# SSM table preparation: in-place complex product for the B tables, paired direct-term matmuls in one PSUM bank, and a queue for the T-table stores

A Trainium2 kernel in Tile, reviewed for correctness before it was run.

## The reference

~~~python
import math
import jax, jax.numpy as jnp
from jax import lax
import numpy as np
D_MODEL = 1024
BATCH = 1
SEQ = 512
DEPTH = 2
N_MIXERS = 2
N_HEADS = 16
HEAD_DIM = D_MODEL // N_HEADS
Q_BLOCK = 128
SSM_GROUP = 16
N_GROUPS = D_MODEL // SSM_GROUP
STATE = 64
D_FF = ((8 * D_MODEL // 3 + 127) // 128) * 128
CONV_W = 3
N_ATTN = (DEPTH + 1) // 2
N_SSM = DEPTH // 2
EPS = 1e-6
DT_MIN = 1e-3
DT_MAX = 1e-1
kernel_name = "hybrid_stickbreak_s5_convffn_adaln"
def rms_norm(x, g):
    xf = x.astype(jnp.float32)
    y = xf * lax.rsqrt(jnp.mean(xf * xf, axis=-1, keepdims=True) + EPS)
    return (y * g.astype(jnp.float32)).astype(x.dtype)
def modulate(h, shift, scale):
    return h * (1 + scale[:, None, :]) + shift[:, None, :]
def stick_breaking_attention(h, w_qkv, w_o):
    b, s, d = h.shape
    q, k, v = jnp.split(h @ w_qkv, 3, axis=-1)
    to_heads = lambda t: t.reshape(b, s, N_HEADS, HEAD_DIM).transpose(0, 2, 1, 3)
    q, k, v = to_heads(q), to_heads(k), to_heads(v)
    kf = k.astype(jnp.float32)
    vf = v.astype(jnp.float32)
    n_blk = s // Q_BLOCK
    qb = q.reshape(b, N_HEADS, n_blk, Q_BLOCK, HEAD_DIM).transpose(2, 0, 1, 3, 4)
    key_pos = jnp.arange(s)
    scale = HEAD_DIM ** -0.5
    def block(args):
        q_blk, blk_idx = args
        q_pos = blk_idx * Q_BLOCK + jnp.arange(Q_BLOCK)
        z = jnp.einsum('bhqd,bhkd->bhqk', q_blk.astype(jnp.float32), kf) * scale
        mask = key_pos[None, :] < q_pos[:, None]
        log_beta = jax.nn.log_sigmoid(z)
        log_1mb = jnp.where(mask, jax.nn.log_sigmoid(-z), 0.0)
        suffix = lax.cumsum(log_1mb, axis=3, reverse=True) - log_1mb
        w = jnp.where(mask, jnp.exp(log_beta + suffix), 0.0)
        o = jnp.einsum('bhqk,bhkd->bhqd', w, vf)
        return o.astype(h.dtype)
    o = lax.map(block, (qb, jnp.arange(n_blk)))
    o = o.transpose(1, 0, 3, 2, 4).reshape(b, s, d)
    return o @ w_o
def s5_ssm(h, w_in, a_re, a_im, log_dt, b_re, b_im, c_re, c_im, d_skip, w_glu, b_glu, w_o):
    b, s, d = h.shape
    u = h @ w_in
    uf = u.astype(jnp.float32)
    ug = uf.reshape(b, s, N_GROUPS, SSM_GROUP)
    lam = lax.complex(a_re.astype(jnp.float32), a_im.astype(jnp.float32))
    dt = jnp.exp(log_dt.astype(jnp.float32))[:, None]
    lam_bar = jnp.exp(lam * dt)
    b_mat = lax.complex(b_re.astype(jnp.float32), b_im.astype(jnp.float32))
    b_bar = ((lam_bar - 1) / lam)[..., None] * b_mat
    bu = jnp.einsum('gph,bsgh->bsgp', b_bar, ug.astype(jnp.complex64))
    a_seq = jnp.broadcast_to(lam_bar, (1, s, N_GROUPS, STATE))
    def combine(e1, e2):
        a1, x1 = e1
        a2, x2 = e2
        return a2 * a1, a2 * x1 + x2
    _, states = lax.associative_scan(combine, (a_seq, bu), axis=1)
    c_mat = lax.complex(c_re.astype(jnp.float32), c_im.astype(jnp.float32))
    y = jnp.einsum('ghp,bsgp->bsgh', c_mat, states).real.reshape(b, s, d)
    y = (y + d_skip.astype(jnp.float32) * uf).astype(h.dtype)
    z = jax.nn.gelu(y)
    g = z * jax.nn.sigmoid(z @ w_glu + b_glu)
    return g @ w_o
def conv_ffn(h, w_up, conv_w, conv_b, w_down):
    up = h @ w_up
    up = lax.conv_general_dilated(
        up, conv_w[:, None, :], window_strides=(1,), padding=[(CONV_W - 1, 0)],
        dimension_numbers=('NWC', 'WIO', 'NWC'), feature_group_count=2 * D_FF) + conv_b
    gate, val = jnp.split(up, 2, axis=-1)
    return (jax.nn.silu(gate) * val) @ w_down
def setup_inputs(seed: int = 0) -> dict:
    key = jax.random.key(seed)
    ks = iter(jax.random.split(key, 40))
    nrm = lambda shape, std: jax.random.normal(next(ks), shape, jnp.float32) * std
    D, G, P, H, F = D_MODEL, N_GROUPS, STATE, SSM_GROUP, D_FF
    n_idx = jnp.arange(P, dtype=jnp.float32)
    inp = {}
    inp["x"] = nrm((BATCH, SEQ, D), 1.0)
    inp["c"] = nrm((BATCH, D), 1.0)
    inp["norm_mix"] = 1.0 + nrm((DEPTH, D), 0.02)
    inp["norm_ffn"] = 1.0 + nrm((DEPTH, D), 0.02)
    inp["w_mod"] = nrm((DEPTH, D, 6 * D), 0.5 * D ** -0.5)
    inp["b_mod"] = nrm((DEPTH, 6 * D), 0.02)
    inp["w_qkv"] = nrm((N_ATTN, D, 3 * D), D ** -0.5)
    inp["w_o_attn"] = nrm((N_ATTN, D, D), D ** -0.5)
    inp["w_in_ssm"] = nrm((N_SSM, D, D), D ** -0.5)
    inp["a_re"] = -0.5 + nrm((N_SSM, G, P), 0.01)
    inp["a_im"] = math.pi * n_idx + nrm((N_SSM, G, P), 0.01)
    inp["log_dt"] = jax.random.uniform(next(ks), (N_SSM, G), jnp.float32,
                                       math.log(DT_MIN), math.log(DT_MAX))
    inp["b_re"] = nrm((N_SSM, G, P, H), (2 * H) ** -0.5)
    inp["b_im"] = nrm((N_SSM, G, P, H), (2 * H) ** -0.5)
    inp["c_re"] = nrm((N_SSM, G, H, P), (2 * P) ** -0.5 * 4.0)
    inp["c_im"] = nrm((N_SSM, G, H, P), (2 * P) ** -0.5 * 4.0)
    inp["d_skip"] = nrm((N_SSM, D), 1.0)
    inp["w_glu"] = nrm((N_SSM, D, D), D ** -0.5)
    inp["b_glu"] = nrm((N_SSM, D), 0.02)
    inp["w_o_ssm"] = nrm((N_SSM, D, D), D ** -0.5)
    inp["w_up"] = nrm((DEPTH, D, 2 * F), D ** -0.5)
    inp["conv_w"] = nrm((DEPTH, CONV_W, 2 * F), CONV_W ** -0.5)
    inp["conv_b"] = nrm((DEPTH, 2 * F), 0.02)
    inp["w_down"] = nrm((DEPTH, F, D), F ** -0.5)
    inp["norm_out"] = 1.0 + nrm((D,), 0.02)
    inp["w_fin"] = nrm((D, 2 * D), 0.5 * D ** -0.5)
    inp["b_fin"] = nrm((2 * D,), 0.02)
    return inp
def reference(x, c, norm_mix, norm_ffn, w_mod, b_mod, w_qkv, w_o_attn, w_in_ssm,
              a_re, a_im, log_dt, b_re, b_im, c_re, c_im, d_skip, w_glu, b_glu, w_o_ssm,
              w_up, conv_w, conv_b, w_down, norm_out, w_fin, b_fin):
    c_act = jax.nn.silu(c)
    for i in range(DEPTH):
        mod = c_act @ w_mod[i] + b_mod[i]
        sh1, sc1, g1, sh2, sc2, g2 = jnp.split(mod, 6, axis=-1)
        h = modulate(rms_norm(x, norm_mix[i]), sh1, sc1)
        j = i // N_MIXERS
        if i % N_MIXERS == 0:
            y = stick_breaking_attention(h, w_qkv[j], w_o_attn[j])
        else:
            y = s5_ssm(h, w_in_ssm[j], a_re[j], a_im[j], log_dt[j], b_re[j], b_im[j],
                       c_re[j], c_im[j], d_skip[j], w_glu[j], b_glu[j], w_o_ssm[j])
        x = x + g1[:, None, :] * y
        h = modulate(rms_norm(x, norm_ffn[i]), sh2, sc2)
        x = x + g2[:, None, :] * conv_ffn(h, w_up[i], conv_w[i], conv_b[i], w_down[i])
    fin = c_act @ w_fin + b_fin
    sh, sc = jnp.split(fin, 2, axis=-1)
    return modulate(rms_norm(x, norm_out), sh, sc)
_drawn_inputs = setup_inputs
def setup_inputs(seed=0):
    import zlib
    import numpy as np
    out = dict(_drawn_inputs(seed))
    spreads = {}
    factors = {'norm_mix': 8.0,
     'norm_ffn': 7.087,
     'a_re': 64.0,
     'b_im': 2.688,
     'c_im': 2.677,
     'b_glu': 64.0,
     'conv_b': 7.45,
     'norm_out': 8.333,
     'b_re': 2.978,
     'c_re': 2.949,
     'b_fin': 2.902}
    for name, (base, spread) in spreads.items():
        noise = np.random.default_rng([zlib.crc32(name.encode()), seed]).standard_normal(out[name].shape)
        drawn = base * np.exp(spread * noise) if base else spread * noise
        out[name] = __import__('jax').numpy.asarray(drawn.astype(out[name].dtype))
    for name, factor in factors.items():
        out[name] = (out[name] * factor).astype(out[name].dtype)
    return out
~~~

## The kernel before

This version passed the check below.

Parts that the change does not touch are left out, as marked.

~~~python
import math
from contextlib import ExitStack, contextmanager
from itertools import count
import concourse.bass as bass
import concourse.tile as tile
from concourse import mybir
F32 = mybir.dt.float32
F32R = mybir.dt.float32r
BF16 = mybir.dt.bfloat16
I32 = mybir.dt.int32
AF = mybir.ActivationFunctionType
ALU = mybir.AluOpType
PSUM = bass.MemoryType.PSUM
DRAM = bass.MemoryType.DRAM
P = 128
T = 512
D = 1024
KD = D // P
F = 2816
NF = F // P
NH = 16
HD = 64
NG = 64
NPAIR = NG // 2
GROUPS = (8, 8, 6)
CH = 8
NC = T // CH
EPS = 1e-6
NW = 5
STATK = 0
STATN = 2
HEADK = 5
HEADS = 1
HEADW = (9, 10, 11, 12)
UPRE = 12
NACC = 6
NIDLE = (5, 2, 5)
USTG = (6, 7)
BGU = 2
PACE = 6.0
NHOLD = 2
APIN = 7
FILL = (7, 8, 13, 16)
FILL0 = (8, 10, 12, 14)
FILL7 = (6, 9, 12, 15)
TST = (0, 2, 3)
FINK = 4
FINV = (0, 2, 3, 6)
FINP = slice(0, 192), slice(192, 384)
FINT = 1
FORD = (0, 1, 2, 3, 4, 5, 7, 6)
NGLU = 5
NU = 4
NPRE = 3
KPRE = 5
NWT = 6
TAIL = 3
QK = 'kq'
BGA = 3
ZM = ((1, 0), (1, 1), (3, 0), (3, 1))
TAUX = 7
CACT = (0, 4)
_COLS = [("c0", KD), ("norm_mix", 2 * KD), ("norm_ffn", 2 * KD), ("b_mod", 96), ("norm_out", KD),
         ("b_fin", 16), ("b_glu", KD), ("conv_w", 2 * 3 * 2 * NF), ("conv_b", 2 * 2 * NF),
         ("d_skip", KD), ("log_dt", NPAIR), ("a_re", NPAIR), ("a_im", NPAIR)]
_OFF = {}
# ... lines 67 to 70 left out
NSMALL = _n
NMOD = _OFF["conv_w"]
OUT_SHAPE = (2, D * T // 2)
# ... lines 74 to 76 left out
def _trunk(ctx, tc, I, out, tap):
    nc = tc.nc
    V, S, G, PE, SP = nc.vector, nc.scalar, nc.gpsimd, nc.tensor, nc.sync
    def pool(name, bufs=1, **kw):
        return ctx.enter_context(tc.tile_pool(name=name, bufs=bufs, **kw))
# ... lines 82 to 91 left out
    def bank(p=None, name="ps"):
        p = p or mm
        return p.tile([P, 512], F32, tag="b", name=name)
    x = [xp.tile([P, T], F32, tag=f"x{k}", name=f"x{k}") for k in range(KD)]
    small = cp.tile([P, NSMALL], F32, tag="small", name="small")
    consts = cp.tile([P, 272], F32, tag="consts", name="consts")
    gctx = ExitStack()
    gvp = gctx.enter_context(tc.tile_pool(name="gemv", bufs=1, side="right"))
    cact = gvp.tile([P, D], F32, tag="cact", name="cact")
    crow = wp.tile([P, D], F32, tag="wraw", bufs=3, name="crow")[0:1, :]
    SP.dma_start(crow, I["c"])
    crows = wp.tile([P, D], F32, tag="wraw", bufs=3, name="crows")
# ... lines 104 to 108 left out
    ones = cp.tile([P, P], F32, tag="ones", name="ones")
    V.memset(ones, 1.0)
    V.memset(crows, 0.0)
    epst = cp.tile([P, 1], F32, tag="epst", name="epst")
    V.memset(epst, EPS)
    maskb = cp.tile([P, T], BF16, tag="maskb", name="maskb")
    def sm(name, i=0, n=KD):
        o = _OFF[name] + i
        return small[:, o:o + n]
# ... lines 118 to 123 left out
    def load_w(src, n=D, name="w", own=None, lined=False):
        raw = wp.tile([P, D], F32, tag="wraw", bufs=3, name=name + "_r")
# ... lines 126 to 133 left out
        if own:
            wh, wl = (own.tile([P, D], F32R, tag=name + g, name=name + g) for g in ("_h", "_l"))
        else:
            wh = wp.tile([P, D], F32R, tag="wH", bufs=NW, name=name + "_h")
            wl = wp.tile([P, D], F32R, tag="wL", bufs=NW, name=name + "_l")
# ... lines 139 to 150 left out
    def head_w(srcs, nm):
        hx = ExitStack()
        own = hx.enter_context(tc.tile_pool(name=f"hw{nm}", bufs=1, side="right", reuse_waits="tile"))
# ... lines 154 to 158 left out
    raw = cp.tile([P, 112], F32, tag="modraw", name="modraw")
    mod = cp.tile([P, 112], F32, tag="mod", name="mod")
    G.memset(raw, 0.0)
    def gemv_step(col, pinned=True, w=None, load=True, lined=False, queue=SP, hold=ExitStack):
        if w is None:
            third = pin.get("third")
            if third and next(third[1]) % 3 == 2:
                w = third[0].tile([P, D], F32, tag="wg3", bufs=1, name=f"wg{col}")
            else:
                w = gvp.tile([P, D], F32, tag="wg", bufs=2, name=f"wg{col}")
# ... lines 169 to 195 left out
    def scale_of(name, l, base):
        a = cp.tile([P, KD], F32, tag=f"A{name}{l}", name=f"A{name}{l}")
        V.scalar_tensor_tensor(a, mod[:, base:base + KD], 1.0, sm(name, l * KD), ALU.add, ALU.mult)
        return a
    HALF = (slice(0, T // 2), slice(T // 2, T))
    FULL = slice(0, T)
    def new_acc():
        return np_.tile([P, T], F32, tag="acc", bufs=1, name="acc")
    def acc_sq(acc, k, cr=FULL):
        if k == 0:
            S.activation(acc[:, cr], x[0][:, cr], AF.Square)
        else:
            sq = np_.tile([P, T], F32, tag="sq", bufs=2, name="sq")
            pin["sq"] = S.activation(sq[:, cr], x[k][:, cr], AF.Square)
            V.tensor_tensor(acc[:, cr], acc[:, cr], sq[:, cr], ALU.add)
    def rstd_new(acc):
        dg = np_.tile([P, T], F32, tag="dg", bufs=1, name="dg")
        return dict(acc=acc, ps=bank(aux, "stat"), dg=dg, bc=dg)
    def sqrt_table():
        warm = np_.tile([P, 64], F32, tag="warm", bufs=1, name="warm")[:, 0:1]
        tc.keep_in_program_order(S.activation(warm, ones[:, 0:1], AF.Abs_reciprocal_sqrt))
    def rstd_y(R, cr, pinned=False, more=(), between=lambda: None, ahead=False, w=1):
# ... lines 218 to 227 left out
        v, y, t = (np_.tile([P, 4 * w], F32, tag=g, bufs=2, name=g)[:, :t1 - t0] for g, w in (("nv", 1), ("ny", 4), ("ntm", 1)))
# ... lines 229 to 234 left out
    def rstd_stat(R, cr, pinned=False):
# ... lines 236 to 239 left out
        t = np_.tile([P, T], F32, tag="sq", bufs=2, name="ntw")[:, :cr.stop - cr.start]
# ... lines 241 to 244 left out
    def new_h():
        hh = [hp_.tile([P, T], F32R, tag=f"hH{k}", name=f"hH{k}") for k in range(KD)]
        hl = [hp_.tile([P, T], F32R, tag=f"hL{k}", name=f"hL{k}") for k in range(KD)]
# ... lines 248 to 250 left out
    def norm_tile(h, k, bc, a, b, cr=FULL, pinned=False, first=None, mid=None):
        n = cr.stop - cr.start
        t = np_.tile([P, T], F32, tag="nt1", bufs=2, name="nt1")[:, :n]
        u = np_.tile([P, T], F32, tag="nt2", bufs=1, name="nt2")[:, :n]
# ... lines 255 to 304 left out
    def out_proj(wsrc, rhs, gcol, acc2, nm, tail=TAIL, perm=False, n=D, after=lambda: None, part=(), last=None, head=None, getw=None, step=lambda: None, early={}):
# ... lines 306 to 308 left out
        getw = getw or (lambda mt: early[mt] if mt in early else load_w(wsrc(mt), n=n, name=f"{nm}{mt}"))
        def cols(ap, cr):
            return half_cols(ap, cr) if perm and cr != FULL else ap[:, cr]
        def run(ps, w, cr, mid={}, k0=0, pinned=False):
# ... lines 313 to 341 left out
        R = rstd_new(acc2)
# ... lines 343 to 360 left out
    def ffn(l, R, prep=None, last=None, hook=lambda: None):
# ... lines 362 to 365 left out
        with ExitStack() as fc:
            fp = fc.enter_context(tc.tile_pool(name=f"ffn{l}", bufs=1, reuse_waits="tile"))
# ... lines 368 to 382 left out
            def conv(i, s, ps):
                mt = s * NF + i
                ca = fp.tile([P, T], F32, tag=f"ca{s}", bufs=2, name=f"ca{s}")
# ... lines 386 to 392 left out
            def unit_out(i, j, pss, nxt=lambda: None):
                cg = conv(i, 0, pss[0])
                nxt()
                m = bank(aux if i < 2 else mm, "gm") if prep else fp.tile([P, T], F32, tag="gm", bufs=1, name="gm")
# ... lines 397 to 401 left out
                gh = fp.tile([P, T], F32R, tag=f"gH{j}", name=f"gH{i}")
                gl = fp.tile([P, T], F32R, tag=f"gL{j}", name=f"gL{i}")
# ... lines 404 to 415 left out
            for gi, gn in enumerate(GROUPS):
# ... lines 417 to 420 left out
                if gi == 0:
# ... lines 422 to 430 left out
                    warm = np_.tile([P, 64], F32, tag="warm", bufs=1, name="warms")[:, 0:1]
# ... lines 432 to 466 left out
    def attention(acc, sq7):
        with ExitStack() as av_, ExitStack() as ac:
            vp = av_.enter_context(tc.tile_pool(name="attnv", bufs=1, reuse_waits="tile"))
            otile = lambda i, nm: vp.tile([P, T], F32, tag=f"o{i}", name=nm)
            wgs = vp.tile([P, 4, D], F32, tag="vn", name="wgs")
# ... lines 472 to 478 left out
            a = cp.tile([P, KD], F32, tag="Amix0", name="Amix0")
            def loads(k):
                for v in (1, 0):
                    wload(v, k)
                raw = wp.tile([P, D], F32, tag="wraw", bufs=3, name=f"wv{k}_r")
# ... lines 484 to 486 left out
            def high(k):
                w = [wp.tile([P, D], F32R, tag=f"w{g.upper()}", bufs=NW, name=f"wv{k}_{g}") for g in "hl"]
# ... lines 489 to 508 left out
            R = rstd_new(acc)
            R["bc"] = {0: bank(aux, "rbc"), T // 2: bank(name="rbc")}
            rb = np_.tile([P, T], F32, tag="sq", bufs=2, name="rb")
            raw0 = wp.tile([P, D], F32, tag="wraw", bufs=3, name="wv0_r")
# ... lines 513 to 515 left out
            wv0 = [wp.tile([P, D], F32R, tag=f"w{g.upper()}", bufs=NW, name=f"wv0_{g}") for g in "hl"]
# ... lines 517 to 538 left out
            nt = np_.tile([P, T], F32, tag="nt1", bufs=2, name="nt1_0")
            af = np_.tile([P, T], F32, tag="nt2", bufs=1, name="nt2_0")
# ... lines 541 to 556 left out
            HI, LO = ((0, 0), (0, 1)), ((1, 0),)
# ... lines 558 to 606 left out
            vn = vp.tile([P, 4, D], F32, tag="vn", name="vn")
# ... lines 608 to 615 left out
            warm = np_.tile([P, 64], F32, tag="warm", bufs=1, name="warm")[:, 0:1]
            pe_pin(S.activation(warm, ones[:, 0:1], AF.Sigmoid))
            ap = ac.enter_context(tc.tile_pool(name="attn", bufs=1, reuse_waits="tile"))
            pin["third"] = ap, count()
            kz = [[ap.tile([P, T], F32R, tag=f"kz{b}{h2}", name=f"kz{b}{h2}") for h2 in range(2)] for b in range(2)]
# ... lines 621 to 645 left out
            def proj(pr, todo=None):
# ... lines 647 to 656 left out
                def evict(s, ps):
                    lo, hi = slice(0, HD), slice(HD, P)
                    if s:
                        kl = kz[pr % 2]
                        st = [ap.tile([P, T], F32R, tag=g, bufs=2, name=f"{g}{pr}") for g in ("kA", "kB")]
                    else:
                        st = [np_.tile([P, T], F32, tag=g, bufs=2, name=f"q_{g}{pr}").bitcast(F32R) for g in ("sq", "nt1")]
# ... lines 664 to 675 left out
            def z_row(pr, i, order=free):
# ... lines 677 to 688 left out
                for h2 in range(2):
                    om = ap.tile([P, n], F32, tag=f"om{i}", bufs=2, name="om")
# ... lines 691 to 694 left out
            def t_grp(pr, gi, order=free):
                js = ((0,), (1,), (2, 3))[gi]
                for h2 in range(2):
# ... lines 698 to 703 left out
                    t = ap.tile([P, T], F32, tag="wT", bufs=NWT, name="wT")
# ... lines 705 to 707 left out
            def av(pr, js, order=free):
                if 0 in js:
                    po[pr] = bank(name=f"o{pr}")
                for j in js:
                    for h2 in range(2):
                        src = wT[pr, h2, min(j, 2)]
                        src = src[:, 256:384] if j == 3 else src[:, :T - j * P]
                        hd = (2 * pr + h2) * HD
                        pe_pin(PE.matmul(po[pr][h2 * HD:(h2 + 1) * HD, j * P:], vn[:, j, hd:hd + HD], src, start=j == 0, stop=j == 3))
                if 3 in js and pr >= 6:
                    S.activation(oh[pr], po[pr], AF.Copy)
                    V.tensor_tensor(ol[pr], po[pr], oh[pr].bitcast(F32), ALU.subtract)
                elif 3 in js:
                    o = otile(pr, f"oT{pr}")
                    order("S", lambda: S.activation(o, po[pr], AF.Copy))
                    tap(f"o{pr}", o)
                    oT[pr] = o
            def window(pr, units, fill=FILL, hooks={}):
                n, done = len(units), 0
                pv = pr - 1
                for st, share in enumerate(fill):
# ... lines 729 to 800 left out
            def o_tiles(k):
                oh[k], ol[k] = (hp_.tile([P, T], F32R, tag=f"h{g}{k}", name=f"o{g}{k}") for g in "HL")
            def o_split(k, order=follow):
                o_tiles(k)
                order("S", lambda: S.activation(oh[k], oT[k], AF.Copy))
                order("V", lambda: V.tensor_tensor(ol[k], oT[k], oh[k].bitcast(F32), ALU.subtract))
            def out_w(mt):
                part.append([load_w(wsrc(mt), name=f"wo{mt}", lined=True), None])
            def out_w2():
                out_w(1)
# ... lines 811 to 814 left out
            def wo_unit(mt, k):
                if not k:
                    part[mt][1] = bank(name=f"wo{mt}")
                if oh[k] is None:
                    o_split(k)
# ... lines 820 to 832 left out
            R = out_proj(wsrc, list(zip(oh, ol)), mcol(0, 2, 0), acc2, "wo", part=[(w, ps, 7) for w, ps in part], early=early,
                         head=([up_src(0, q, s) for q in range(2) for s in range(2)], "upo"))
        return R
    sB = dram.tile([8, P, 2, 512], F32, tag="sB", name="sB")
    sC = dram.tile([8, P, 8, P], F32, tag="sC", name="sC")
    sT = dram.tile([8, P, 8, P], F32, tag="sT", name="sT")
    sR = dram.tile([8, P, 2, 256], F32, tag="sR", name="sR")
    sL = dram.tile([2, 8, NPAIR * P], F32, tag="sL", name="sL")
    decay = cp.tile([P, NPAIR], F32, tag="decay", name="decay")
    def ssm_prep(fc):
        pp = fc.enter_context(tc.tile_pool(name="prep", bufs=1, reuse_waits="tile"))
        E = G
        def cmul(orr, oi, ar, ai, br, bi, t1, t2, e=E):
            e.tensor_tensor(t1, ar, br, ALU.mult)
            e.tensor_tensor(t2, ai, bi, ALU.mult)
            e.tensor_tensor(orr, t1, t2, ALU.subtract)
            e.tensor_tensor(t1, ar, bi, ALU.mult)
            e.tensor_tensor(t2, ai, br, ALU.mult)
            e.tensor_tensor(oi, t1, t2, ALU.add)
        def bcast(ap, n):
            return ap.rearrange("p (q o) -> p q o", o=1).to_broadcast([P, ap.shape[1], n])
        def gen():
            pw = pp.tile([P, 2, 9, NPAIR], F32, tag="pw", name="pw")
            npi = pp.tile([P, 9, NPAIR], F32, tag="npi", name="npi")
            fr, fi = (pp.tile([P, NPAIR], F32, tag=g, name=g) for g in ("fr", "fi"))
            tc1 = ExitStack()
            pt_ = tc1.enter_context(tc.tile_pool(name="prept", bufs=1, reuse_waits="tile"))
            def v32(tag, n=NPAIR, dt=F32):
                return pt_.tile([P, n], dt, tag=tag, name=tag)
            def expo(dst, src):
                xx, k, r, p = (v32(f"e{q}") for q in range(4))
                ki = v32("eki", dt=I32)
                MAGIC = 12582912.0
                V.tensor_scalar(xx, src, -87.0, 88.0, ALU.max, ALU.min)
                V.tensor_scalar(k, xx, 1.4426950408889634, MAGIC, ALU.mult, ALU.add)
                V.tensor_scalar(k, k, MAGIC, None, ALU.subtract)
                V.scalar_tensor_tensor(r, k, -0.693145751953125, xx, ALU.mult, ALU.add)
                V.scalar_tensor_tensor(r, k, -1.4286068203094173e-06, r, ALU.mult, ALU.add)
                cs = [1 / 5040, 1 / 720, 1 / 120, 1 / 24, 1 / 6, 0.5, 1.0]
                V.tensor_scalar(p, r, cs[0], None, ALU.mult)
                for c in cs[1:]:
                    V.scalar_tensor_tensor(p, p, c, r, ALU.add, ALU.mult)
                V.tensor_scalar(k, k, 8388608.0, 127.0 * 8388608.0, ALU.mult, ALU.add)
                V.tensor_copy(ki, k)
                V.scalar_tensor_tensor(dst, p, 1.0, ki.bitcast(F32), ALU.add, ALU.mult)
            are, aim = sm("a_re", 0, NPAIR), sm("a_im", 0, NPAIR)
            dt, mag, ph = v32("dt"), v32("mag"), v32("ph")
            expo(dt, sm("log_dt", 0, NPAIR))
            V.tensor_tensor(ph, are, dt, ALU.mult)
            expo(mag, ph)
# ... lines 883 to 885 left out
            NA = 9
            an, k, co, si = (pt_.tile([P, NA, NPAIR], F32, tag=g, name=g) for g in ("an", "sk", "co", "si"))
            for q in range(NA):
                V.tensor_scalar(an[:, q, :], ph, float(1 << q), None, ALU.mult)
            MAGIC = 12582912.0
            V.tensor_scalar(k, an, 0.15915494309189535, MAGIC, ALU.mult, ALU.add)
            V.tensor_scalar(k, k, MAGIC, None, ALU.subtract)
            for c in (-6.28125, -0.0019350051879882812, -3.019916050561233e-07):
                V.scalar_tensor_tensor(an, k, c, an, ALU.mult, ALU.add)
# ... lines 895 to 901 left out
            for q in range(4):
                for ri, u in enumerate((co, si)):
                    V.tensor_tensor(pw[:, ri, 1 << q, :], mag, u[:, q, :], ALU.mult)
                if q < 3:
                    V.tensor_tensor(mag, mag, mag, ALU.mult)
            V.tensor_copy(decay, mag)
            tmp, tmp2 = (pt_.tile([P, 3, NPAIR], F32, tag=g, name=g) for g in ("c1", "c2"))
            for n, base in ((1, 2), (3, 4)):
                m0, m1 = (pw[:, ri, base:base + 1, :].to_broadcast([P, n, NPAIR]) for ri in range(2))
                cmul(pw[:, 0, base + 1:base + 1 + n, :], pw[:, 1, base + 1:base + 1 + n, :], pw[:, 0, 1:1 + n, :], pw[:, 1, 1:1 + n, :], m0, m1, tmp[:, :n, :], tmp2[:, :n, :])
            E.tensor_scalar(npi, pw[:, 1], -1.0, 0.0, ALU.mult, ALU.add)
            den, lr, t1, t2 = v32("den"), v32("lr"), v32("ft1"), v32("ft2")
            V.tensor_scalar(lr, pw[:, 0, 1, :], 1.0, None, ALU.subtract)
            li = pw[:, 1, 1, :]
            V.tensor_tensor(t1, are, are, ALU.mult)
            V.tensor_tensor(t2, aim, aim, ALU.mult)
            V.tensor_tensor(den, t1, t2, ALU.add)
            V.reciprocal(den, den)
            V.tensor_tensor(t1, lr, are, ALU.mult)
            V.tensor_tensor(t2, li, aim, ALU.mult)
            V.tensor_tensor(fr, t1, t2, ALU.add)
            V.tensor_tensor(fr, fr, den, ALU.mult)
            V.tensor_tensor(t1, li, are, ALU.mult)
            V.tensor_tensor(t2, lr, aim, ALU.mult)
            V.tensor_tensor(fi, t1, t2, ALU.subtract)
            V.tensor_tensor(fi, fi, den, ALU.mult)
            yield
            yield
            lf = pt_.tile([P, 2, 8, NPAIR], F32, tag="lf", name="lf")
            lt1, lt2 = (pt_.tile([P, 8, NPAIR], F32, tag=g, name=g) for g in ("lt1", "lt2"))
            f0, f1 = (f.rearrange("p (o q) -> p o q", o=1).to_broadcast([P, 8, NPAIR]) for f in (fr, fi))
            cmul(lf[:, 0, ::-1, :], lf[:, 1, ::-1, :], pw[:, 0, :8, :], pw[:, 1, :8, :], f0, f1, lt1, lt2)
            yield
            yield
            def lf_out():
                pt = bank(aux, "ptl")
                for m in range(4):
                    pe_pin(PE.transpose(pt[:, m * P:(m + 1) * P], lf[:, m // 2, m % 2 * 4:m % 2 * 4 + 4, :].rearrange("p a q -> p (a q)"), ident))
                lt = pt_.tile([P, 4, P], F32, tag="lt", name="lt")
                S.activation(lt.rearrange("p m n -> p (m n)"), pt, AF.Copy)
                SP.dma_start(sL.rearrange("r (s a) (q n) -> (a q) (r s) n", s=2, n=P), lt)
            HP = NPAIR // 2
            for hb in range(2):
                ps_ = slice(hb * HP, (hb + 1) * HP)
                tb = pt_.tile([P, 2, HP, NC], F32, tag="tb", name="tb")
                tt = pt_.tile([P, 2, HP, 32], F32, tag="tt", name="tt")
                E.memset(tb[:, 0, :, 0:1], 1.0)
                E.memset(tb[:, 1, :, 0:1], 0.0)
                for q in range(6):
                    n = 1 << q
                    e0, e1 = bcast(co[:, 3 + q, ps_], n), bcast(si[:, 3 + q, ps_], n)
                    cmul(tb[:, 0, :, n:2 * n], tb[:, 1, :, n:2 * n], tb[:, 0, :, :n], tb[:, 1, :, :n], e0, e1, tt[:, 0, :, :n], tt[:, 1, :, :n])
                    if q > 3:
                        yield
                        yield
                    if hb == 0 and q == 4:
                        lf_out()
                for ri in range(2):
                    G.dma_start(sR[hb * 4:(hb + 1) * 4, :, ri, :].rearrange("b p n -> p b n"), tb[:, ri].rearrange("p (b q) c -> p b (q c)", b=4))
            tc1.close()
            tc2 = ExitStack()
            pb = tc2.enter_context(tc.tile_pool(name="prepb", bufs=1, reuse_waits="tile"))
            kza = pb.tile([P, 2, 112 + P], F32, tag="kz", name="kz")
            bda = pb.tile([P, 2, 2, 4, 32], F32, tag="bd", name="bd")
            E.memset(kza[:, :, :112], 0.0)
            E.memset(bda, 0.0)
            t1 = pb.tile([P, 4 * 144], F32, tag="t1", name="t1")
            t2 = pb.tile([P, 4 * 144], F32, tag="t2", name="t2")
            bb = pb.tile([P, 2, NPAIR, 16], F32, tag="bb", name="bb")
            ball = pb.tile([P, 2, NPAIR, 16], F32, tag="bl", name="ball")
            for ri in range(2):
                G.dma_start(ball[:, ri].rearrange("p a b -> p (a b)"), I[("b_re", "b_im")[ri]])
            def v3(t):
                return t[:, :512].rearrange("p (q o) -> p q o", o=16)
            cmul(bb[:, 0], bb[:, 1], ball[:, 0], ball[:, 1], bcast(fr, 16), bcast(fi, 16), v3(t1), v3(t2))
            yield
            yield
            yield
            def direct(bi, bd, cl):
                pk = bank(aux, f"pk{bi}")
                for ri in range(2):
                    for q in range(4):
                        pe_pin(PE.matmul(pk[q * 32:(q + 1) * 32, :P], bd[:, ri, q, :], cl[:, ri, q, 0:8, :].rearrange("p a h -> p (a h)"), start=ri == 0, stop=ri == 1))
                kz = kza[:, bi % 2, :]
                S.activation(kz[:, 112:], pk[:, :P], AF.Copy)
                V.scalar_tensor_tensor(kz[:, 112:128], delta, sm("d_skip", bi, 1), kz[:, 112:128], ALU.mult, ALU.add)
            def t_out(bi, js):
                kz = kza[:, bi % 2, :]
                for j in js:
                    held(sT[bi].rearrange("(h j) g c -> j g h c", j=8)[j], kz[:, 112 - 16 * j:240 - 16 * j])
            def held(out, in_):
                tc.keep_in_program_order(SP.dma_start(out, in_))
            def load_bl(bi):
                put = held if bi else G.dma_start
                lam = pb.tile([P, 2, 512], F32, tag="lam", name="lam")
                bt = pb.tile([P, 2, 512], F32, tag="bt", name="bt")
                cs = slice(bi * 512, (bi + 1) * 512)
                for ri in range(2):
                    put(lam[:, ri, :], sL[ri, :, cs].rearrange("(o j) x -> o j x", o=1).to_broadcast([16, 8, 512]))
                    put(bt[:, ri, :], I[("b_reT", "b_imT")[ri]][:, cs].rearrange("h (o x) -> h o x", o=1).to_broadcast([16, 8, 512]))
                return lam, bt
            def cl_out(bi, cl):
                for ri in range(2):
                    for g2 in range(2):
                        held(sC[bi, ri * 64:ri * 64 + 64].rearrange("n (q g) c -> g n q c", g=2)[g2],
                             cl[g2 * 64:g2 * 64 + 64, ri, :, 1:, :].rearrange("n q a h -> n q (a h)"))
            owe = None
            nxt = load_bl(0)
            for bi in range(8):
                qs = slice(bi * 4, bi * 4 + 4)
                bl = pb.tile([P, 2, 512], F32, tag="bl", name="bl")
                lam, bt = nxt
                cmul(bl[:, 0], bl[:, 1], lam[:, 0], lam[:, 1], bt[:, 0], bt[:, 1], t1[:, :512], t2[:, :512])
                yield
                if owe:
                    cl_out(bi - 1, owe[2])
                    direct(*owe)
                bc = pb.tile([P, 2, 4, 16], F32, tag="bc", name="bc")
                for ri in range(2):
                    held(bc[:, ri].rearrange("p a b -> p (a b)"), I[("c_re", "c_im")[ri]][:, bi * 64:(bi + 1) * 64])
                yield
                cl = pb.tile([P, 2, 4, 9, 16], F32, tag="cl", name="cl")
                def v4(t):
                    return t[:, :4 * 144].rearrange("p (q a h) -> p q a h", q=4, a=9)
                def cpv(ap):
                    v = ap[:, :, qs].rearrange("p a q -> p q a")
                    return v.rearrange("p q (a o) -> p q a o", o=1).to_broadcast([P, 4, 9, 16])
                def cv(ri):
                    return bc[:, ri].rearrange("p q (o h) -> p q o h", o=1).to_broadcast([P, 4, 9, 16])
                E.tensor_tensor(v4(t1), cv(0), cpv(pw[:, 0]), ALU.mult)
                E.tensor_tensor(v4(t2), cv(1), cpv(npi), ALU.mult)
                E.tensor_tensor(cl[:, 0], v4(t1), v4(t2), ALU.add)
                E.tensor_tensor(v4(t1), cv(0), cpv(npi), ALU.mult)
                E.tensor_tensor(v4(t2), cv(1), cpv(pw[:, 0]), ALU.mult)
                E.tensor_tensor(cl[:, 1], v4(t1), v4(t2), ALU.subtract)
                bd = bda[:, bi % 2]
                for g2 in range(2):
                    rr = slice(g2 * 64, g2 * 64 + 64)
                    E.tensor_copy(bd[rr, :, :, g2 * 16:g2 * 16 + 16], bb[rr, :, qs, :])
                if owe:
                    t_out(bi - 1, range(4))
                owe = bi, bd, cl
                yield
                held(sB[bi].rearrange("p r n -> p (r n)"), bl.rearrange("p r n -> p (r n)"))
                if bi < 7:
                    nxt = load_bl(bi + 1)
                if bi:
                    t_out(bi - 1, range(4, 8))
                yield
            cl_out(7, owe[2])
            direct(*owe)
            t_out(7, range(8))
            tc2.close()
        g = gen()
# ... lines 1056 to 1063 left out
    sU = dram.tile([8, CH, P, NC], F32, tag="sU", name="sU")
    sV = dram.tile([T + 1, D], F32, tag="sV", name="sV")
    def ssm(R):
# ... lines 1067 to 1069 left out
        with ExitStack() as zc:
            zp = zc.enter_context(tc.tile_pool(name="ssz", bufs=1, reuse_waits="tile"))
            zf = [zp.tile([P, T], F32, tag=f"z{k}", name=f"z{k}") for k in range(KD)]
            blk = [dict() for _ in range(8)]
            with ExitStack() as sc:
                tp = sc.enter_context(tc.tile_pool(name="sst", bufs=1, reuse_waits="tile"))
                def load_scan(bi):
                    d = blk[bi]
                    d["B"] = tp.tile([P, 2, 512], F32, tag="pB", bufs=2, name="pB")
                    d["R"] = tp.tile([P, 2, 256], F32, tag="pR", bufs=2, name="pR")
                    for g, src in (("B", sB), ("R", sR)):
                        follow("P", lambda: SP.dma_start(d[g].rearrange("p r n -> p (r n)"), src[bi].rearrange("p r n -> p (r n)")))
                def load_out(bi):
                    d = blk[bi]
                    d["T"] = tp.tile([P, 8, P], F32, tag="pT", bufs=2, name="pT")
                    d["C"] = tp.tile([P, 8, P], F32, tag="pC", bufs=2, name="pC")
# ... lines 1086 to 1091 left out
                hx, ws = pin["hw"]
                hd = [(ws[bi], bank(name=f"u{bi}")) for bi in range(4)]
                head_mm(R, h, a, b, hd)
                hx.close()
                sp = sc.enter_context(tc.tile_pool(name="ssm", bufs=1, reuse_waits="tile"))
                dense = []
                def run(n):
                    for q in range(min(n, len(dense))):
                        dense.pop(0)()
                def mm(*q, **kw):
                    pe_pin(PE.matmul(*q, **kw))
                def u_out(bi, ps):
                    d = blk[bi]
                    ut = sp.tile([P, CH, NC], F32, tag="ut", bufs=2, name="ut")
                    S.activation(ut, ps.rearrange("p (c j) -> p j c", j=CH), AF.Copy)
                    (S if bi < 4 else G).dma_start(sU[bi].rearrange("j p c -> p j c"), ut)
                    u = d["u"] = sp.tile([P, 8, NC], F32, tag="u", bufs=NU, name="u")
# ... lines 1109 to 1113 left out
                rhos = [sp.tile([P, 4, NC], F32, tag=f"rho{q}", name=f"rho{q}") for q in range(2)]
                sts = [sp.tile([P, 8, NC], F32, tag=f"st{q}", name=f"st{q}") for q in range(2)]
# ... lines 1116 to 1118 left out
                def st_scan(bi):
                    d = blk[bi]
                    u = d["u"]
                    rho = rhos[bi % 2]
                    S.activation(rho[:, :, 1:], decay[:, bi * 4:bi * 4 + 4].rearrange("p (q o) -> p q o", o=1).to_broadcast([P, 4, NC - 1]), AF.Copy)
                    pv = bank(aux, name=f"pv{bi}")
                    for q in range(4):
                        for ri in range(2):
                            for g2 in range(2):
                                mm(pv[g2 * 64:g2 * 64 + 64, ri * 256 + q * 64:ri * 256 + q * 64 + 64],
                                   d["B"][:, ri, q * P + g2 * 64:q * P + g2 * 64 + 64], u[:, 2 * q + g2, :], start=True, stop=True)
                    R = d["R"]
                    v2 = pv.rearrange("p (r n) -> p r n", r=2)
                    cosb, sinb = (R[:, q:q + 1, :].to_broadcast([P, 2, 256]) for q in range(2))
                    rho = rho.rearrange("p q c -> p (q c)")
                    def tmp(tag, bufs=1):
                        return sp.tile([P, 2, 256], F32, tag=tag, bufs=bufs, name=tag)
                    m1, m2, vr = tmp("m1", 2), tmp("m2"), tmp("vr")
                    V.tensor_tensor(m1, v2, cosb, ALU.mult)
                    V.tensor_tensor(m2, v2[:, ::-1, :], sinb, ALU.mult)
                    for ri in range(2):
                        V.tensor_tensor(m1[:, ri], m1[:, ri], m2[:, ri], (ALU.add, ALU.subtract)[ri])
                        V.tensor_tensor_scan(vr[:, ri], rho, m1[:, ri], 0.0, ALU.mult, ALU.add)
                    s1, s2 = tmp("m1", 2), tmp("m2")
                    V.tensor_tensor(s1, vr, cosb, ALU.mult)
                    V.tensor_tensor(s2, vr[:, ::-1, :], sinb, ALU.mult)
                    for ri in range(2):
                        pin["comb"] = V.tensor_tensor(s1[:, ri], s1[:, ri], s2[:, ri], (ALU.subtract, ALU.add)[ri])
                    d["s1"] = s1
                    if not bi:
                        st_state(bi)
                def st_state(bi, pins=()):
# ... lines 1151 to 1153 left out
                    with behind_head(pins):
                        for ri in range(2):
                            for g2 in range(2):
                                S.activation(st[ri * 64:ri * 64 + 64].rearrange("p (q g) c -> p q g c", g=2)[:, :, g2, 1:],
                                             s1[g2 * 64:g2 * 64 + 64, ri].rearrange("p (q c) -> p q c", q=4)[:, :, :NC - 1], AF.Copy)
                def st_out(bi):
                    d = blk[bi]
                    u, st = d["u"], d["st"]
                    py = bank(aux, name=f"py{bi}")
                    for src, tab in ((u, "T"), (st, "C")):
                        for q in range(4):
# ... lines 1165 to 1167 left out
                    yn = d["yn"] = sp.tile([P, 8, 4, 16], F32, tag="yn", bufs=2, name="yn")
                    ins = S.activation(yn.rearrange("p i q h -> p q i h"), py.rearrange("p (q i h) -> p q i h", q=4, i=8), AF.Copy)
                    if bi < 7:
                        st_state(bi + 1, [ins])
                def st_tr(bi):
                    yn = blk[bi]["yn"]
                    for i in range(4):
                        pe_pin(PE.transpose(pz[:, i * P:(i + 1) * P], yn[:, 2 * i:2 * i + 2].rearrange("p i q h -> p (i q h)"), ident))
                    for i in range(2):
                        for g2 in range(2):
# ... lines 1178 to 1180 left out
                def u_units(bi):
                    with behind_head(pin["head"][HEADW[bi - 4]]):
                        w = load_w(I["w_in"][bi * P:(bi + 1) * P, :], name=f"win{bi}")
                    ps = bank(name=f"u{bi}")
                    def unit(k):
                        mm3(ps, wk(w, k), (h[0][k], h[1][k]), k == 0, k == KD - 1, True)
# ... lines 1187 to 1189 left out
                def glu_units(k):
                    with behind_head([u_loads]):
                        w = load_w(I["w_gluk"][k * P:(k + 1) * P, :], n=NGLU * P, name=f"wglk{k}")
                    S.activation(zh[0][k], zf[k], AF.Copy)
                    pin["low"] = V.tensor_tensor(zh[1][k], zf[k], zh[0][k].bitcast(F32), ALU.subtract)
                    dense.extend(lambda mt=mt: mm3(gb[mt], wk(w, mt), (zh[0][k], zh[1][k]), k == 0, k == KD - 1, True) for mt in range(NGLU))
# ... lines 1196 to 1235 left out
            gp = zc.enter_context(tc.tile_pool(name="ssg", bufs=1, reuse_waits="tile"))
            gz = []
            for mt in range(KD):
# ... lines 1239 to 1245 left out
                sg = gp.tile([P, T], F32, tag="sg", bufs=2, name="sgl")
                S.activation(sg, ps, AF.Sigmoid, bias=sm("b_glu", mt, 1))
                V.tensor_tensor(zf[mt], sg, zf[mt], ALU.mult)
                gh = gp.tile([P, T], F32R, tag=f"gzH{mt}", name=f"gzH{mt}")
                gl = gp.tile([P, T], F32R, tag=f"gzL{mt}", name=f"gzL{mt}")
# ... lines 1251 to 1256 left out
            R = out_proj(lambda mt: I["w_os"][mt * P:(mt + 1) * P, :], gz, mcol(1, 2, 0), acc2, "wos", perm=True, after=lambda: bg(min(1, sum(q[0] is not None for q in bgq) - 24)),
# ... lines 1258 to 1260 left out
    warm0 = np_.tile([P, 64], F32, tag="warm", bufs=1, name="warm")[:, 0:1]
# ... lines 1262 to 1275 left out
    for k in range(KD):
        sq = acc if k == 0 else np_.tile([P, T], F32, tag=("sq", "nt1")[k % 2], bufs=2, name="sq")
# ... lines 1278 to 1284 left out
    R = attention(acc, sq)
    for k in range(KD):
        tap(f"x1_{k}", x[k])
    R = ffn(0, R, prep=ssm_prep)
    for k in range(KD):
        tap(f"x2_{k}", x[k])
    R = ssm(R)
# ... lines 1292 to 1294 left out
    H = T // 2
    out_t = out[0].rearrange("(d t) -> d t", t=H)
    out_n = out[1].rearrange("(t d) -> t d", d=D)
    with ExitStack() as fctx:
        F_ = {}
        def hook():
            bg(1000)
            gctx.close()
            op = F_["op"] = fctx.enter_context(tc.tile_pool(name="fin", bufs=1, side="right", reuse_waits="tile"))
            F_["a"] = scale_of("norm_out", 0, mcol(2, 1, 0))
            sF = dram.tile([D], F32, tag="sF", name="sF")
            SP.dma_start(sF.rearrange("(k p) -> p k", p=P), b)
            F_["brow"] = op.tile([P, D], F32, tag="brow", name="brow")
            SP.dma_start(F_["brow"], sF.rearrange("(o d) -> o d", o=1).to_broadcast([P, D]))
        ca, cb = HALF
        def last(R):
            op, a, brow = F_["op"], F_["a"], F_["brow"]
            bcs, bci = R["bc"][:, ca], R["y"]
            sq = op.tile([P, T], F32, tag="sq", name="sq7")
            sqi = V.tensor_tensor(sq[:, cb], x[KD - 1][:, cb], x[KD - 1][:, cb], ALU.mult)
            xa = [op.tile([P, H], F32, tag=f"xa{k}", name=f"xa{k}") for k in range(KD)]
# ... lines 1316 to 1325 left out
            o2 = [op.tile([P, 2, H], F32, tag=f"o2{q}", name="fo") for q in range(4)]
            for q, k in enumerate(FORD):
                t = op.tile([P, H], F32, tag="t", bufs=4, name="ft")
# ... lines 1329 to 1336 left out
            on = [op.tile([P, 512], F32, tag="on", bufs=4, name="fn") for q in range(4)]
            def scaled(cs):
                S.activation(on[0][:, cs], pt[0][:, cs], AF.Copy, scale=y[:, 0:1])
                G.tensor_tensor(on[0][:, cs], on[0][:, cs], brow[:, cs], ALU.add)
            def fused(q, cs):
                tt, c = divmod(q, 2)
                pe_pin(V.scalar_tensor_tensor(on[q][:, cs], pt[q][:, cs], y[:, tt:tt + 1], brow[:, c * 512 + cs.start:c * 512 + cs.stop], ALU.mult, ALU.add))
            def store(q, cs, eng=SP):
                tt, c = divmod(q, 2)
                eng.dma_start(out_n[tt * P:(tt + 1) * P, c * 512 + cs.start:c * 512 + cs.stop], on[q][:, cs])
# ... lines 1347 to 1420 left out
def kernel(**inputs):
# ... lines 1422 to 1425 left out
    aps = {k: nc.dram_tensor(f"in_{k}_dram", arrays[f"in_{k}_dram"].shape, F32, kind="ExternalInput").ap()
           for k in (n[3:-5] for n in arrays)}
    out = nc.dram_tensor("out_0_dram", OUT_SHAPE, F32, kind="ExternalOutput").ap()
# ... lines 1429 to 1433 left out
~~~

## The change

The change shortens the preparation of the SSM tables that runs beside the first FFN. The B-table product is formed in place in `lam` by `cmul_in`, which frees the `bl` buffer, and `cl` becomes double-buffered with `ball` borrowing one of its slots. The direct-term matmuls of two blocks then share one PSUM bank and one call of `direct`. The `sT` stores of the finished blocks go into a list `ts` and are issued a half block at a time between the other DMAs.

~~~diff
--- before.py
+++ after.py
@@ -848,8 +848,15 @@
             e.tensor_tensor(orr, t1, t2, ALU.subtract)
             e.tensor_tensor(t1, ar, bi, ALU.mult)
             e.tensor_tensor(t2, ai, br, ALU.mult)
             e.tensor_tensor(oi, t1, t2, ALU.add)
+        def cmul_in(ar, ai, br, bi, t1, t2, e=E):
+            e.tensor_tensor(t1, ai, br, ALU.mult)
+            e.tensor_tensor(t2, ai, bi, ALU.mult)
+            e.tensor_tensor(br, ar, br, ALU.mult)
+            e.tensor_tensor(bi, ar, bi, ALU.mult)
+            e.tensor_tensor(ar, br, t2, ALU.subtract)
+            e.tensor_tensor(ai, bi, t1, ALU.add)
         def bcast(ap, n):
             return ap.rearrange("p (q o) -> p q o", o=1).to_broadcast([P, ap.shape[1], n])
         def gen():
             pw = pp.tile([P, 2, 9, NPAIR], F32, tag="pw", name="pw")
@@ -967,25 +974,28 @@
             E.memset(bda, 0.0)
             t1 = pb.tile([P, 4 * 144], F32, tag="t1", name="t1")
             t2 = pb.tile([P, 4 * 144], F32, tag="t2", name="t2")
             bb = pb.tile([P, 2, NPAIR, 16], F32, tag="bb", name="bb")
-            ball = pb.tile([P, 2, NPAIR, 16], F32, tag="bl", name="ball")
+            ball = pb.tile([P, 2 * 4 * 9 * 16], F32, tag="cl", bufs=2, name="ball")[:, :2 * NPAIR * 16].rearrange("p (r q h) -> p r q h", r=2, q=NPAIR)
             for ri in range(2):
                 G.dma_start(ball[:, ri].rearrange("p a b -> p (a b)"), I[("b_re", "b_im")[ri]])
             def v3(t):
                 return t[:, :512].rearrange("p (q o) -> p q o", o=16)
             cmul(bb[:, 0], bb[:, 1], ball[:, 0], ball[:, 1], bcast(fr, 16), bcast(fi, 16), v3(t1), v3(t2))
             yield
             yield
             yield
-            def direct(bi, bd, cl):
-                pk = bank(aux, f"pk{bi}")
-                for ri in range(2):
+            def direct(blocks):
+                pk = bank(aux, f"pk{blocks[0][0]}")
+                cols = [slice(n * P, (n + 1) * P) for n in range(len(blocks))]
+                for (bi, bd, cl), cs in zip(blocks, cols):
                     for q in range(4):
-                        pe_pin(PE.matmul(pk[q * 32:(q + 1) * 32, :P], bd[:, ri, q, :], cl[:, ri, q, 0:8, :].rearrange("p a h -> p (a h)"), start=ri == 0, stop=ri == 1))
-                kz = kza[:, bi % 2, :]
-                S.activation(kz[:, 112:], pk[:, :P], AF.Copy)
-                V.scalar_tensor_tensor(kz[:, 112:128], delta, sm("d_skip", bi, 1), kz[:, 112:128], ALU.mult, ALU.add)
+                        for ri in range(2):
+                            pe_pin(PE.matmul(pk[q * 32:(q + 1) * 32, cs], bd[:, ri, q, :], cl[:, ri, q, 0:8, :].rearrange("p a h -> p (a h)"), start=ri == 0, stop=ri == 1))
+                for (bi, bd, cl), cs in zip(blocks, cols):
+                    kz = kza[:, bi % 2, :]
+                    S.activation(kz[:, 112:], pk[:, cs], AF.Copy)
+                    V.scalar_tensor_tensor(kz[:, 112:128], delta, sm("d_skip", bi, 1), kz[:, 112:128], ALU.mult, ALU.add)
             def t_out(bi, js):
                 kz = kza[:, bi % 2, :]
                 for j in js:
                     held(sT[bi].rearrange("(h j) g c -> j g h c", j=8)[j], kz[:, 112 - 16 * j:240 - 16 * j])
@@ -1004,24 +1014,32 @@
                 for ri in range(2):
                     for g2 in range(2):
                         held(sC[bi, ri * 64:ri * 64 + 64].rearrange("n (q g) c -> g n q c", g=2)[g2],
                              cl[g2 * 64:g2 * 64 + 64, ri, :, 1:, :].rearrange("n q a h -> n q (a h)"))
-            owe = None
+            owe, ts = [], []
             nxt = load_bl(0)
+            def t_next():
+                if ts:
+                    t_out(*ts.pop(0))
             for bi in range(8):
                 qs = slice(bi * 4, bi * 4 + 4)
-                bl = pb.tile([P, 2, 512], F32, tag="bl", name="bl")
                 lam, bt = nxt
-                cmul(bl[:, 0], bl[:, 1], lam[:, 0], lam[:, 1], bt[:, 0], bt[:, 1], t1[:, :512], t2[:, :512])
+                cmul_in(lam[:, 0], lam[:, 1], bt[:, 0], bt[:, 1], t1[:, :512], t2[:, :512])
+                if len(ts) > 2:
+                    t_next()
                 yield
-                if owe:
-                    cl_out(bi - 1, owe[2])
-                    direct(*owe)
+                if bi:
+                    cl_out(bi - 1, owe[-1][2])
+                if len(owe) > 1 or bi == 7:
+                    direct(owe)
+                    for q, _, _ in owe:
+                        ts += [(q, range(4)), (q, range(4, 8))]
+                    owe = []
                 bc = pb.tile([P, 2, 4, 16], F32, tag="bc", name="bc")
                 for ri in range(2):
                     held(bc[:, ri].rearrange("p a b -> p (a b)"), I[("c_re", "c_im")[ri]][:, bi * 64:(bi + 1) * 64])
                 yield
-                cl = pb.tile([P, 2, 4, 9, 16], F32, tag="cl", name="cl")
+                cl = pb.tile([P, 2 * 4 * 9 * 16], F32, tag="cl", bufs=2, name="cl").rearrange("p (r q a h) -> p r q a h", r=2, q=4, a=9)
                 def v4(t):
                     return t[:, :4 * 144].rearrange("p (q a h) -> p q a h", q=4, a=9)
                 def cpv(ap):
                     v = ap[:, :, qs].rearrange("p a q -> p q a")
@@ -1037,20 +1055,18 @@
                 bd = bda[:, bi % 2]
                 for g2 in range(2):
                     rr = slice(g2 * 64, g2 * 64 + 64)
                     E.tensor_copy(bd[rr, :, :, g2 * 16:g2 * 16 + 16], bb[rr, :, qs, :])
-                if owe:
-                    t_out(bi - 1, range(4))
-                owe = bi, bd, cl
+                held(sB[bi].rearrange("p r n -> p (r n)"), lam.rearrange("p r n -> p (r n)"))
+                t_next()
+                owe.append((bi, bd, cl))
                 yield
-                held(sB[bi].rearrange("p r n -> p (r n)"), bl.rearrange("p r n -> p (r n)"))
+                t_next()
                 if bi < 7:
                     nxt = load_bl(bi + 1)
-                if bi:
-                    t_out(bi - 1, range(4, 8))
                 yield
-            cl_out(7, owe[2])
-            direct(*owe)
+            cl_out(7, owe[0][2])
+            direct(owe)
             t_out(7, range(8))
             tc2.close()
         g = gen()
         def step():
~~~

## The check

The check is the build for the chip, then a run in the instruction-level simulator with its race detector on. The run must end, and the outputs must be finite and agree with the reference within bounds. The ways it can end:

A. it passes
B. a data race: two accesses to the same memory (SBUF, PSUM or DRAM) that nothing orders, a PSUM bank conflict among them
C. a semaphore race: a wait that different increments can meet, or an increment or clear that is not ordered with a wait and can change what the wait sees
D. deadlock or hang: instructions wait on each other for ever, whether the build finds the cycle, the simulator stops, or the run times out
E. NaN or inf turns up in an output or on the way
F. wrong values: finite, but they differ from the reference by more than the check allows
G. a read of memory that was never written or still holds another tile's data, or an access out of bounds
H. the build refuses the kernel: no space, an operand or instruction that the hardware rules do not allow, or a check of the builder such as low-precision accumulation
I. the chip stops the program with an error

## The review, before the run

**In-place product.** `cmul_in` computes t1 = ai·br and t2 = ai·bi before `br` and `bi` are overwritten by ar·br and ar·bi. It then writes ar = br − t2 and ai = bi + t1. The algebra is right, and all six operations run on one engine with tracked operands.

**`lam` reuse.** `held(sB[bi]..., lam...)` is issued before `load_bl(bi + 1)`. The single `lam` slot is therefore refilled only after that store has completed. Both are on SP in this order, so there is no cycle.

**`cl` slots.** Two slots are first written in the order ball, cl0, cl1, cl2 and so on.
- cl1 needs ball, whose last reader is the `bb` product, already issued.
- cl2 needs cl0, whose readers are `cl_out(0)` at trip 1 and `direct` at trip 2. Both are issued before cl2's first write.
- The views hold: `ball` uses 1024 of 1152 columns, and 2·4·9·16 = 1152.

**`bda`.** Block bi+2 overwrites half bi%2 only after the `direct` that read it. Safe.

**PSUM.** Two blocks use columns 0–127 and 128–255 of one bank. With `ri` innermost, each quadrant's group runs start then stop before the next group's start clears the written-bits there. A later start clears bits, not data (the Trainium skill, "PSUM — Partial Sum Buffer"), so block 0's finished sums survive. The evacuations are written after all the matmuls.

**Space.** `bl` gives back 4096 bytes per partition and the second `cl` takes 4608, so the pool grows by 512 bytes. The free room is not visible; this is a small risk of a refusal.

**Yields.** There are four per block before and after, so `step` sees the same count.

**`kza` and the store queue `ts`.** This needs counting. `direct` runs on [0,1] at trip 2, [2,3] at trip 4, [4,5] at trip 6, [6] at trip 7, and [7] after the loop. Each in-loop call pushes two halves per block. Each trip pops at most two, plus one more at the top if `len(ts) > 2`.

| Trip | ts at top | pushed | popped | left |
|---|---|---|---|---|
| 2 | 0 | 4 | 2 | 2 |
| 3 | 2 | 0 | 2 | 0 |
| 4 | 0 | 4 | 2 | 2 |
| 5 | 2 | 0 | 2 | 0 |
| 6 | 0 | 4 | 2 | 2 |
| 7 | 2 | 2 | 2 | 2 |

The test `len(ts) > 2` never holds at the top of a trip. The order is safe for `kza`: blocks 0 and 1 are fully stored before trip 4 rewrites their halves, and block 4 before trip 7 rewrites half 0.

At the end, 14 halves were pushed and 12 popped. `(6, range(4))` and `(6, range(4, 8))` remain. After the loop come only `cl_out(7, owe[0][2])`, `direct(owe)`, `t_out(7, range(8))` and `tc2.close()`. `ts` is local to `gen` and nothing drains it. The old loop always issued both halves of block bi−1 during trip bi, so it had no such remainder.

Consequently `sT[6]` is never written. `load_out(6)` allocates the `pT` tile for that block, and `st_out(6)` uses it through `((u, "T"), (st, "C"))`. The tile `sT` as a whole has writers, but none covers this slice, so no dependency can help. The simulator holds NaN there. From block 6 it would spread through `zf`, the GLU matmul and the projection into every output.

This place deserves the least trust. The remaining doubt is the form of the report: as a read of unwritten DRAM, or as NaN in a later instruction or in the output.

Chances: A 4%, B 2%, C 1%, D 3%, E 36%, F 4%, G 44%, H 5%, I 1%.

Forecast: G

## The result

The version produced NaN or inf.

~~~text
NonfiniteError: sT_114 has 131072 nan elements, 100%
~~~

## The repair

A later version passed the same check. Against the failing version:

~~~diff
--- before.py
+++ after.py
@@ -1018,21 +1018,23 @@
             owe, ts = [], []
             nxt = load_bl(0)
             def t_next():
                 if ts:
                     t_out(*ts.pop(0))
             for bi in range(8):
                 qs = slice(bi * 4, bi * 4 + 4)
                 lam, bt = nxt
                 cmul_in(lam[:, 0], lam[:, 1], bt[:, 0], bt[:, 1], t1[:, :512], t2[:, :512])
-                if len(ts) > 2:
+                if bi == 7:
                     t_next()
                 yield
+                if bi == 7:
+                    t_next()
                 if bi:
                     cl_out(bi - 1, owe[-1][2])
                 if len(owe) > 1 or bi == 7:
                     direct(owe)
                     for q, _, _ in owe:
                         ts += [(q, range(4)), (q, range(4, 8))]
                     owe = []
                 bc = pb.tile([P, 2, 4, 16], F32, tag="bc", name="bc")
                 for ri in range(2):
~~~

## Why

**The fault.** The `sT` stores now go through the list `ts`, and the list is not empty when `gen` ends. Each `direct(owe)` inside the loop is followed by `ts += [(q, range(4)), (q, range(4, 8))]`, two halves per block. `t_next` takes one half each time it finds something.

`direct` runs inside the loop on blocks [0, 1] at trip 2, [2, 3] at trip 4, [4, 5] at trip 6 and [6] at trip 7. That is seven blocks, so 14 halves are pushed. The two unconditional `t_next()` calls in each trip find work only in trips 2 to 7, so they take 12.

The third call stands under `if len(ts) > 2:` at the top of a trip. At the top of trips 2 to 7 the list holds 0, 2, 0, 2, 0 and 2 halves, so this test is never true.

At the end of trip 6 the list holds both halves of block 5. Trip 7 appends the two halves of block 6 and takes the two of block 5. After the loop come `cl_out(7, owe[0][2])`, `direct(owe)`, `t_out(7, range(8))` and `tc2.close()`. None of them touches `ts`, so `(6, range(4))` and `(6, range(4, 8))` are dropped and `sT[6]` is never written.

**The message.** `sT` has shape `[8, P, 8, P]`, so one block has 128 · 8 · 128 = 131072 elements. One step of `t_out` writes 8 · 16 · 128 = 16384 of them, and a half writes 65536. The report `sT_114 has 131072 nan elements, 100%` is therefore exactly one whole block: both halves are missing, as the count says. All other blocks are stored, so the block is number 6. The whole tensor has 1048576 elements, so the 100% must refer to the part that was looked at.

The simulator fills memory that was never written with NaN. The check found that NaN on the way, which makes this case E. It was not found in an output.

**The repair.** In trip 7 it calls `t_next()` once before the first `yield` and once after it, both ahead of `direct(owe)`. Those two calls take the halves of block 5. The loop after `direct(owe)` then appends the halves of block 6, and the two existing calls of the trip take them. Takes rise from 12 to 14 and match the pushes.

This cures the fault: the stores to `sT[6]` are now issued, after `direct` has put block 6 into half 0 of `kza`. Block 7 later fills half 1, and block 5 has been sent by then.

Both added calls are needed, since each removes one leftover half. Dropping `if len(ts) > 2:` together with the call under it changes nothing by itself, because that test never held. `cmul_in`, the two `cl` slots, the borrowed `ball` slot and the shared PSUM bank are left unchanged by the repair, and the repaired version passed, so they have no part in this failure.

**Not settled.** The statements that read `sT` lie in left-out lines, so the reading instruction is not shown. The message does not give the block index; it follows from the count. What the suffix `_114` counts is not shown.

## On a chip

Yes, it would do harm: no store to `sT[6]` is issued, so block 6 would be computed with whatever bytes that DRAM held, and any wrong values would pass on through `zf` and the GLU matmul. This rests on the code alone; nothing shown says what such memory holds on a chip, so the result there need not be NaN.

## The review in hindsight

The review named the cause and chose another letter. The deciding step was the trip table for `ts`, closed by "14 halves were pushed and 12 popped", together with the observation that nothing after the loop drains the list. Both match the repair, and the prediction that `sT[6]` stays unwritten matches the size in the message.

The letter went wrong at "The remaining doubt is the form of the report". The review gave G 44% and E 36%, although it had already written "The simulator holds NaN there".

`sT` is allocated once under its own tag in the `dram` pool, so the missing slice has no earlier tile's data to be refused, and the access is inside the tensor. What remains is a read that returns the NaN fill, which here a check for non-finite values reported. The wording of G, "a read of memory that was never written", covers such a read too, so the letter was settled only by the message.

The forecast that NaN would spread to every output was not tested, since the report came at `sT` itself.

## What to carry to other kernels

When direct stores are replaced by a queue that is emptied at fixed points, add up pushes and pops over all trips, and look for a drain after the loop. Work out the list length at each conditional pop: a test such as `len(ts) > 2` may never be true. Compare the size in a NaN message with the size of one block or half block, since it can tell how many stores are missing. A slice that no store reaches in a DRAM tile with its own tag showed up here as NaN.
